# A change to a kernel

A Trainium2 kernel in Tile. Each change is traced through the code before it is run; then its result is given, and at the end why.

## The inputs

From the reference program:

~~~python
D_MODEL = 1024
BATCH = 1
SEQ = 256
DEPTH = 2
CHUNK = 64
Q_BLOCK = 128
EPS = 1e-6
A_HEADS = 8
A_NOPE = 64
A_ROPE = 32
A_VDIM = 64
A_QLORA = 256
A_KVLORA = 128
ROPE_THETA = 10000.0
B_HEADS = 4
B_DIM = 64
POOL_WINDOWS = (2, 4, 8, 16)
POOL_CH = 64
A_WIDTH = A_HEADS * A_VDIM
B_WIDTH = B_HEADS * B_DIM
C_WIDTH = len(POOL_WINDOWS) * POOL_CH
D_MIX = A_WIDTH + B_WIDTH + C_WIDTH
A_IN = A_QLORA + A_KVLORA + A_ROPE
B_IN = 3 * B_WIDTH
D_IN = A_IN + B_IN + C_WIDTH
N_GROUPS = 4
EXPERTS_PER_GROUP = 8
TOP_K_INNER = 2
D_EXPERT = 256
kernel_name = 'hybrid_mla_stickbreak_pool_hmoe'
_drawn_inputs = setup_inputs
def setup_inputs(seed: int = 0) -> dict:
    key = jax.random.key(seed)
    ks = jax.random.split(key, 20)
    L, D = DEPTH, D_MODEL
    def nrm(k, shape, fan_in):
        return jax.random.normal(k, shape, jnp.float32) * (fan_in ** -0.5)
    def gain(k, shape):
        return 1.0 + 0.02 * jax.random.normal(k, shape, jnp.float32)
    return {
        'x': jax.random.normal(ks[0], (BATCH, SEQ, D), jnp.float32),
        'norm1_g': gain(ks[1], (L, D)),
        'w_in': nrm(ks[2], (L, D, D_IN), D),
        'q_norm_g': gain(ks[3], (L, A_QLORA)),
        'w_uq': nrm(ks[4], (L, A_QLORA, A_HEADS * (A_NOPE + A_ROPE)), A_QLORA),
        'kv_norm_g': gain(ks[5], (L, A_KVLORA)),
        'w_ukv': nrm(ks[6], (L, A_KVLORA, A_HEADS * (A_NOPE + A_VDIM)), A_KVLORA),
        'pool_w': nrm(ks[7], (L, len(POOL_WINDOWS), POOL_CH, POOL_CH), POOL_CH),
        'pool_scale': gain(ks[8], (L, C_WIDTH)),
        'w_out': nrm(ks[9], (L, D_MIX, D), D_MIX),
        'norm2_g': gain(ks[10], (L, D)),
        'w_group': nrm(ks[11], (L, D, N_GROUPS), D),
        'b_group': 0.01 * jax.random.normal(ks[12], (L, N_GROUPS), jnp.float32),
        'w_expert': nrm(ks[13], (L, D, N_GROUPS * EXPERTS_PER_GROUP), D),
        'b_expert': 0.01 * jax.random.normal(ks[14], (L, N_GROUPS * EXPERTS_PER_GROUP), jnp.float32),
        'w_gate': nrm(ks[15], (L, N_GROUPS, EXPERTS_PER_GROUP, D, D_EXPERT), D),
        'w_up': nrm(ks[16], (L, N_GROUPS, EXPERTS_PER_GROUP, D, D_EXPERT), D),
        'w_down': nrm(ks[17], (L, N_GROUPS, EXPERTS_PER_GROUP, D_EXPERT, D), D_EXPERT),
        'final_g': gain(ks[18], (D,)),
    }
def setup_inputs(seed=0):
    import zlib
    import numpy as np
    out = dict(_drawn_inputs(seed))
    spreads = {}
    factors = {'q_norm_g': 8.0, 'kv_norm_g': 2.823, 'b_group': 3.026, 'final_g': 8.481, 'b_expert': 3.218}
    for name, (base, spread) in spreads.items():
        noise = np.random.default_rng([zlib.crc32(name.encode()), seed]).standard_normal(out[name].shape)
        drawn = base * np.exp(spread * noise) if base else spread * noise
        out[name] = __import__('jax').numpy.asarray(drawn.astype(out[name].dtype))
    for name, factor in factors.items():
        out[name] = (out[name] * factor).astype(out[name].dtype)
    return out
~~~

## The kernel

This version passes the check below.

~~~python
from collections import deque
from contextlib import ExitStack
import numpy as np
import concourse.bass as bass
import concourse.tile as tile
from concourse import mybir
F32 = mybir.dt.float32
I32 = mybir.dt.int32
U32 = mybir.dt.uint32
AF = mybir.ActivationFunctionType
OP = mybir.AluOpType
AX = mybir.AxisListType
L, S, D = 2, 256, 1024
NH, NE, CAP = 8, 32, 32
WIN = (2, 4, 8, 16)
EPS = 1e-6
BIG = 1e30
NSLOT = 22
NV = 57
TAIL = 4
SM_UK, SM_UV, SM_PW, SM_RT = 0, 512, 1024, 1280
class Ring:
    def __init__(self, nc, pool, n):
        self.nc = nc
        self.slots = [pool.tile([128, 2048], F32, name=f"ring{i}") for i in range(n)]
        self.idle = deque(range(n))
        self.reserve = 0
        self.stream = deque()
        self.live = {}
    def pump(self):
        while self.stream and len(self.idle) > self.reserve:
            name, src = self.stream.popleft()
            i = self.idle.popleft()
            self.nc.sync.dma_start(self.slots[i][:src.shape[0], :src.shape[1]], src)
            self.live[name] = i
            while self.stream and callable(self.stream[0]):
                self.stream.popleft()()
    def take(self, name):
        i = self.idle.popleft()
        self.reserve = max(0, self.reserve - 1)
        self.live[name] = i
        return self.slots[i]
    def get(self, name):
        return self.slots[self.live[name]]
    def drop(self, *names, hold=0):
        self.idle.extend(self.live.pop(n) for n in names)
        self.reserve += hold
        self.pump()
def v3(t, a, b, c0=0):
    return t[:, c0:c0 + a * b].rearrange("p (a b) -> p a b", a=a)
class Net:
    def __init__(self, tc, ctx, a):
        self.tc, self.nc, self.a = tc, tc.nc, a
        nc = self.nc
        big = ctx.enter_context(tc.tile_pool(name="big", bufs=1))
        cst = ctx.enter_context(tc.tile_pool(name="cst", bufs=1))
        self.sm = ctx.enter_context(tc.tile_pool(name="sm", bufs=2))
        psp = ctx.enter_context(tc.tile_pool(name="ps", bufs=1, space=bass.MemoryType.PSUM))
        ctx.enter_context(tc.manual_schedule())
        self.ps = psp.tile([128, 8, 512], F32, name="ps")
        self.x = big.tile([128, 2, D], F32, name="x")
        self.ss, self.xq = None, {}
        self.ring = r = Ring(nc, big, NSLOT)
        def load_x(q):
            return lambda: nc.sync.dma_start(self.x[:, :, q * 256:q * 256 + 256], a["x"][q])
        def w(l, k, *idx):
            for i in idx:
                r.stream.append((f"{k}{i}.{l}", a[k][l, i]))
        def we(l, g, *idx):
            for i in idx:
                r.stream.append((f"we{g * 12 + i}.{l}", a["we"][(l * 8 + g) * 12 + i]))
        load_x(0)()
        for k, q in (("wa", 1), ("wqk", 2)):
            w(0, k, 0)
            r.stream.append(load_x(q))
        r.stream.append(load_x(3))
        w(0, "wa", 1)
        w(0, "wqk", 1)
        for l in range(L):
            w(l, "wvu", 0, 1)
            r.stream.append((f"uq.{l}", a["uq"][l]))
            r.stream.append((f"sm.{l}", a["small"][l]))
            w(l, "wo", 3, 2, 0, 1)
            for g in range(8 - TAIL):
                we(l, g, *range(12))
            for g in range(8 - TAIL, 8):
                we(l, g, *range(8))
            for q in range(4):
                for g in range(8 - TAIL, 8):
                    we(l, g, 8 + q)
                if l + 1 < L:
                    w(l + 1, ("wa", "wqk", "wa", "wqk")[q], q // 2)
        r.stream.append(("fg", a["fg"]))
        r.reserve = 7
        c = lambda n, *s, dt=F32: cst.tile([128, *s], dt, name=n)
        self.vec = c("vec", L, NV)
        nc.scalar.dma_start(self.vec, a["vec"])
        self.tq = c("tq", 2, 256)
        self.tk = c("tk", 2, 64)
        self.band = c("band", 4, 160)
        self.mask = c("mask", 384)
        self.ident, self.ones, self.nones = c("ident", 128), c("ones", 128), c("nones", 128)
        self.ntri, self.lower = c("ntri", 128), c("lower", 128)
        self.iota, self.half = c("iota", 32), c("half", 4)
        g = nc.gpsimd
        g.memset(self.ones, 1.0)
        g.memset(self.nones, -1.0)
        g.memset(self.half, -0.5)
        g.affine_select(self.ident, self.ones, pattern=[[1, 128]], compare_op=OP.is_equal, fill=0.0,
                        base=0, channel_multiplier=-1)
        r.pump()
        g.affine_select(self.ntri, self.nones, pattern=[[-1, 128]], compare_op=OP.is_ge, fill=0.0,
                        base=0, channel_multiplier=1)
        g.affine_select(self.lower, self.ones, pattern=[[1, 128]], compare_op=OP.is_gt, fill=0.0,
                        base=0, channel_multiplier=-1)
        nc.scalar.dma_start(self.tk, a["tk"])
        nc.scalar.dma_start(self.tq[64:128, 0], a["tq"])
        nc.scalar.dma_start(self.tq[0:64, 1], a["tq"])
        g.memset(self.tq[0:64, 0], 96.0 ** -0.5)
        g.memset(self.tq[64:128, 1], 96.0 ** -0.5)
        g.memset(self.mask, 0.0)
        g.memset(self.mask[0:64, 64:128], -BIG)
        g.memset(self.mask[0:64, 320:384], -BIG)
        g.iota(self.iota, pattern=[[1, 32]], base=0, channel_multiplier=0,
               allow_small_or_imprecise_dtypes=True)
        nc.scalar.dma_start(self.band, a["band"])
    def mm(self, out, lhsT, rhs, start, stop):
        self.nc.tensor.matmul(out, lhsT, rhs, start=start, stop=stop, skip_group_check=True)
    def tr(self, out, in_):
        self.nc.tensor.transpose(out, in_, self.ident)
    def ev(self, eng, out, in_, scale=None):
        nc = self.nc
        if eng == "a":
            nc.scalar.activation(out, in_, AF.Copy, scale=1.0 if scale is None else scale)
        elif scale is None:
            nc.vector.tensor_copy(out, in_)
        else:
            nc.vector.tensor_scalar(out, in_, scale, None, op0=OP.mult)
    def squares(self, q, junk, engines="aa"):
        if q == 0:
            self.ss = self.sm.tile([128, 2, 4], F32, name="ss")
        for t in range(2):
            xs, acc = self.x[:, t, q * 256:q * 256 + 256], self.ss[:, t, q:q + 1]
            if engines[t] == "a":
                self.nc.scalar.activation(junk[:, t * 256:t * 256 + 256], xs, AF.Square, accum_out=acc)
            else:
                self.nc.vector.scalar_tensor_tensor(junk[:, t * 256:t * 256 + 256], xs, 1.0, xs, op0=OP.mult,
                                                    op1=OP.mult, accum_out=acc)
    def inv_rms(self, name):
        nc = self.nc
        s = self.sm.tile([128, 2], F32, name="s")
        r = self.sm.tile([128, 2], F32, name=name)
        nc.vector.tensor_reduce(s, self.ss, axis=AX.X, op=OP.add)
        nc.vector.tensor_scalar(s, s, 1.0 / D, EPS, op0=OP.mult, op1=OP.add)
        nc.gpsimd.tensor_tensor(r, s, self.half[:, 0:2], op=OP.pow)
        return r
    def transpose_x(self, xT, q, gain, bank):
        b = self.ps[:, bank]
        for i in range(2):
            for t in range(2):
                k = 2 * q + i
                self.tr(b[:, i * 256 + t * 128:i * 256 + t * 128 + 128], self.x[:, t, k * 128:k * 128 + 128])
        for i in range(2):
            self.ev("av"[i], xT[:, 2 * q + i], b[:, i * 256:i * 256 + 256], gain[:, 2 * q + i:2 * q + i + 1])
    def arrive(self, l, q):
        if q == 0:
            self.xT, self.cw = v3(self.ring.take("xT"), 8, 256), self.ring.take("cw")
        self.transpose_x(self.xT, q, self.vec[:, l, 0:8], 3)
        self.squares(q, self.cw)
    def project_in(self, l, q, part):
        ps, xv, mm = self.ps, self.xT, self.mm
        for i in range(2):
            k = 2 * q + i
            if part < 2:
                w = v3(self.ring.get(f"wa{k // 4}.{l}"), 4, 416)[:, k % 4]
                mm(ps[:, 4 + part, 0:416], xv[:, k, part * 128:part * 128 + 128], w, k == 0, k == 7)
            else:
                w = v3(self.ring.get(f"wqk{k // 4}.{l}"), 4, 512)[:, k % 4]
                for b in (2 * part - 4, 2 * part - 3):
                    mm(ps[:, b // 2, b % 2 * 256:b % 2 * 256 + 256], w[:, b * 128:b * 128 + 128], xv[:, k],
                       k == 0 and b % 2 == 0, k == 7)
        if q % 2 and part == 1:
            self.ring.drop(f"wa{q // 2}.{l}")
        if q % 2 and part == 3:
            self.ring.drop(f"wqk{q // 2}.{l}")
    def mixers(self, l):
        nc, ps, ring, vec = self.nc, self.ps, self.ring, self.vec
        sm, mm, ev, tr = self.sm, self.mm, self.ev, self.tr
        V, A, G = nc.vector, nc.scalar, nc.gpsimd
        nc.scalar.preload_act_table_set("natural_log_exp_and_others")
        xv, cw = self.xT, self.cw
        r1 = self.inv_rms("r1")
        dg = v3(cw, 2, 128, 1024)
        for t in range(2):
            V.tensor_scalar(dg[:, t], self.ident, r1[:, t:t + 1], None, op0=OP.mult)
        for t in range(2):
            mm(ps[:, 3, t * 128:t * 128 + 128], self.ones, dg[:, t], True, True)
        bw = ring.take("bw")
        rb, qk, dT = v3(bw, 2, 256), v3(bw, 4, 256, 512), v3(bw, 2, 256, 1536)
        A.activation(rb[:, 0], ps[:, 3, 0:256], AF.Copy, scale=0.125)
        A.activation(rb[:, 1], ps[:, 3, 0:256], AF.Copy)
        sq, s2 = sm.tile([128, 2, 2], F32, name="sq"), sm.tile([128, 2, 2], F32, name="s2")
        for t in range(2):
            A.activation(cw[:, 0:256], ps[:, 4 + t, 0:256], AF.Square, scale=r1[:, t:t + 1],
                         accum_out=sq[:, t, 0:1])
            A.activation(cw[:, 256:384], ps[:, 4 + t, 256:384], AF.Square, scale=r1[:, t:t + 1],
                         accum_out=sq[:, t, 1:2])
        V.tensor_scalar(sq[:, :, 0], sq[:, :, 0], 1.0 / 256, EPS, op0=OP.mult, op1=OP.add)
        V.tensor_scalar(sq[:, :, 1], sq[:, :, 1], 1.0 / 128, EPS, op0=OP.mult, op1=OP.add)
        G.tensor_tensor(s2, sq, self.half.rearrange("p (a b) -> p a b", a=2), op=OP.pow)
        V.tensor_tensor(s2, s2, r1[:, :, None].to_broadcast([128, 2, 2]), op=OP.mult)
        cn, krot = v3(cw, 2, 384), v3(cw, 2, 128, 768)
        cqT, ckT = v3(cw, 2, 256, 1024), cw[:, 1536:1792]
        kt = v3(cw, 4, 32, 1792)
        for t in range(2):
            p = ps[:, 4 + t]
            V.tensor_scalar(cn[:, t, 0:256], p[:, 0:256], s2[:, t, 0:1], None, op0=OP.mult)
            A.activation(cn[:, t, 256:384], p[:, 256:384], AF.Copy, scale=s2[:, t, 1:2])
            r = r1[:, t:t + 1]
            V.scalar_tensor_tensor(kt[:, 2 * t], p[:, 384:416], r, self.tk[:, t, 0:32], op0=OP.mult, op1=OP.mult)
            V.scalar_tensor_tensor(kt[:, 2 * t + 1, 0:16], p[:, 400:416], r, self.tk[:, t, 32:48],
                                   op0=OP.mult, op1=OP.mult)
            V.scalar_tensor_tensor(kt[:, 2 * t + 1, 16:32], p[:, 384:400], r, self.tk[:, t, 48:64],
                                   op0=OP.mult, op1=OP.mult)
            V.tensor_tensor(krot[:, t].rearrange("p (a b) -> p a b", a=4),
                            kt[:, 2 * t, None, :].to_broadcast([128, 4, 32]),
                            kt[:, 2 * t + 1, None, :].to_broadcast([128, 4, 32]), op=OP.add)
        for b in range(2):
            V.tensor_tensor(qk[:, 2 * b:2 * b + 2], v3(ps[:, b], 2, 256),
                            rb[:, b:b + 1].to_broadcast([128, 2, 256]), op=OP.mult)
        vt = ring.take("vt")
        va, vu = v3(vt, 2, 512), v3(vt, 2, 512, 1024)
        w = [v3(ring.get(f"wvu{i}.{l}"), 4, 512) for i in range(2)]
        def values_in(t):
            for k in range(8):
                mm(ps[:, 6 + t], xv[:, k, t * 128:t * 128 + 128], w[k // 4][:, k % 4], k == 0, k == 7)
        values_in(0)
        for t in range(2):
            for j in range(2):
                tr(ps[:, 4, j * 256 + t * 128:j * 256 + t * 128 + 128], cn[:, t, j * 128:j * 128 + 128])
            tr(ps[:, 5, t * 128:t * 128 + 128], cn[:, t, 256:384])
            tr(ps[:, 5, 256 + t * 128:256 + t * 128 + 128], krot[:, t])
        kT = ring.take("kT")
        kv = v3(kT, 8, 256)
        for j in range(2):
            ev("v", cqT[:, j], ps[:, 4, j * 256:j * 256 + 256], vec[:, l, 16 + j:17 + j])
        ev("v", ckT, ps[:, 5, 0:256], vec[:, l, 18:19])
        ev("a", kv[64:128, 0::2], ps[64:128, 5, None, 256:512].to_broadcast([64, 4, 256]))
        ev("a", kv[0:64, 1::2], ps[0:64, 5, None, 256:512].to_broadcast([64, 4, 256]))
        zb = ps[:, 0:4]
        for h in range(4):
            r, j = slice(64 * (h % 2), 64 * (h % 2) + 64), h // 2
            mm(zb[:, h, 0:256], qk[r, 2 + j, 0:128], qk[r, j], True, True)
            mm(zb[:, h, 256:384], qk[r, 2 + j, 128:256], qk[r, j, 128:256], False, True)
        az, sp = ring.take("az"), ring.take("sp")
        az, sp = v3(az, 4, 384), v3(sp, 4, 384)
        for h in (0, 2):
            hs = slice(h, h + 2)
            A.activation(az[:, hs], zb[:, hs, 0:384], AF.Abs)
            A.activation(az[:, hs], az[:, hs], AF.Exp, scale=-1.0)
            A.activation(az[:, hs], az[:, hs], AF.Ln, bias=1.0)
        for h in range(0, 4):
            V.scalar_tensor_tensor(sp[:, h], zb[:, h, 0:384], 0.0, az[:, h], op0=OP.max, op1=OP.add)
            d = sp[:, h].rearrange("p (b q) -> p b q", b=3)[:, 0::2]
            G.affine_select(d, d, pattern=[[0, 2], [1, 128]], compare_op=OP.is_gt, fill=0.0, base=0,
                            channel_multiplier=-1)
        ev("a", vu[:, 0], ps[:, 6], r1[:, 0:1])
        values_in(1)
        ev("a", vu[:, 1], ps[:, 7], r1[:, 1:2])
        ring.drop(f"wvu0.{l}", f"wvu1.{l}", "xT", hold=3)
        qT = ring.take("qT")
        qv = v3(qT, 8, 256)
        uq = ring.get(f"uq.{l}").rearrange("p (r h c) -> p r h c", r=2, h=8)
        small = ring.get(f"sm.{l}")
        for j in range(4):
            b = ps[:, 4 + j % 2]
            for e in range(2):
                for rc in range(2):
                    mm(b[:, e * 256:e * 256 + 256], uq[:, rc, 2 * j + e], cqT[:, rc], rc == 0, rc == 1)
            V.tensor_tensor(qv[:, 2 * j:2 * j + 2], v3(b, 2, 256), self.tq, op=OP.mult)
        ring.drop(f"uq.{l}")
        for j in range(2):
            b = ps[:, 6 + j]
            for e in range(2):
                c = SM_UK + (2 * j + e) * 128
                mm(b[:, e * 256:e * 256 + 256], small[:, c:c + 128], ckT, True, True)
            ev("a", kv[0:64, 4 * j:4 * j + 4:2], v3(b, 2, 256)[0:64])
            ev("v", kv[64:128, 4 * j + 1:4 * j + 4:2], v3(b, 2, 256)[64:128])
        for t in range(2):
            mm(ps[:, 4 + t], ckT[:, t * 128:t * 128 + 128], small[:, SM_UV:SM_UV + 512], True, True)
            ev("av"[t], va[:, t], ps[:, 4 + t])
        ring.drop("cw")
        for h in range(4):
            mm(zb[:, h, 0:384], self.ntri, sp[:, h], False, False)
            mm(zb[:, h, 128:256], self.nones, sp[:, h, 256:384], False, True)
        for h in (0, 2):
            A.activation(sp[:, h:h + 2], zb[:, h:h + 2, 0:384], AF.Exp)
        for h in range(4):
            d = sp[:, h].rearrange("p (b q) -> p b q", b=3)[:, 0::2]
            G.affine_select(d, d, pattern=[[0, 2], [1, 128]], compare_op=OP.is_gt, fill=0.0, base=0,
                            channel_multiplier=-1)
        mx = ring.take("mx")
        mv = v3(mx, 8, 256)
        for wi in range(4):
            o = ps[64 * (wi % 2):64 * (wi % 2) + 64, 6, wi // 2 * 256:wi // 2 * 256 + 256]
            u0, u1 = (vu[:, t, 256 + wi * 64:320 + wi * 64] for t in range(2))
            bd = self.band[:, wi]
            mm(o[:, 0:128], u0, bd[:, 0:128], True, True)
            mm(o[:, 144:256], u1, bd[:, 16:128], True, True)
            mm(o[:, 128:144], u1, bd[:, 144:160], True, False)
            mm(o[:, 128:144], u0, bd[:, 128:144], False, True)
        ev("v", dT, v3(ps[:, 6], 2, 256))
        for j in range(2):
            mm(ps[:, 7, j * 256:j * 256 + 256], small[:, SM_PW + j * 128:SM_PW + j * 128 + 128], dT[:, j], True, True)
        for j in range(2):
            ev("a", mv[:, 6 + j], ps[:, 7, j * 256:j * 256 + 256], vec[:, l, 19 + j:20 + j])
        pw = v3(ring.take("pw"), 5, 384)
        mxm, sums = sm.tile([128, 8, 2], F32, name="mxm"), sm.tile([128, 8, 2], F32, name="sums")
        def scores(h):
            b, s = ps[:, 4 + h % 2], pw[:, h % 3]
            mm(b[:, 0:128], qv[:, h, 0:128], kv[:, h, 0:128], True, True)
            mm(b[:, 128:384], qv[:, h, 128:256], kv[:, h], True, True)
            V.tensor_tensor(s, b[:, 0:384], self.mask, op=OP.add)
            V.tensor_reduce(mxm[:, h, 0:1], s[:, 0:128], axis=AX.X, op=OP.max, negate=True)
            V.tensor_reduce(mxm[:, h, 1:2], s[:, 128:384], axis=AX.X, op=OP.max, negate=True)
            A.activation(s[:, 0:128], s[:, 0:128], AF.Exp, bias=mxm[:, h, 0:1], accum_out=sums[:, h, 0:1])
            A.activation(s[:, 128:384], s[:, 128:384], AF.Exp, bias=mxm[:, h, 1:2], accum_out=sums[:, h, 1:2])
            V.reciprocal(sums[:, h], sums[:, h])
            V.tensor_scalar(s[:, 0:128], s[:, 0:128], sums[:, h, 0:1], None, op0=OP.mult)
            V.tensor_scalar(s[:, 128:384], s[:, 128:384], sums[:, h, 1:2], None, op0=OP.mult)
        def turn(h):
            s = pw[:, h % 3]
            for j in range(3):
                tr(ps[:, 6, j * 128:j * 128 + 128], s[:, j * 128:j * 128 + 128])
            ev("a", pw[:, 3 + h % 2], ps[:, 6, 0:384])
        def values(o, h, v, p):
            r = slice(64 * (h % 2), 64 * (h % 2) + 64)
            c = slice(h * 64, h * 64 + 64)
            mm(o[r, 0:256], v[:, 0, c], p[:, 0:256], True, False)
            mm(o[r, 128:256], v[:, 1, c], p[:, 256:384], False, True)
        scores(0)
        scores(1)
        for h in range(4):
            values(ps[:, 7, h // 2 * 256:h // 2 * 256 + 256], h, vu, sp[:, h])
        ev("a", mv[:, 4:6], v3(ps[:, 7], 2, 256))
        ring.drop("az", "sp", "bw", hold=2)
        po = ps[:, 0:4]
        def project(c, first=False, last=False):
            w = v3(ring.get(f"wo{c // 2}.{l}"), 2, 1024)[:, c % 2]
            for t in range(2):
                for n in range(2):
                    mm(po[:, 2 * t + n], mv[:, c, t * 128:t * 128 + 128], w[:, n * 512:n * 512 + 512], first, last)
            if c % 2:
                ring.drop(f"wo{c // 2}.{l}")
        project(6, True)
        turn(0)
        scores(2)
        turn(1)
        scores(3)
        project(7)
        for j in range(4):
            for h in (2 * j, 2 * j + 1):
                values(ps[:, 7, 0:256], h, va, pw[:, 3 + h % 2])
            ev("a", mv[:, j], ps[:, 7, 0:256])
            if j < 3:
                for h in (2 * j + 2, 2 * j + 3):
                    turn(h)
                    if h + 2 < 8:
                        scores(h + 2)
                project((4, 5, 0)[j])
        project(1)
        project(2)
        w = v3(ring.get(f"wo1.{l}"), 2, 1024)[:, 1]
        for n in range(2):
            for t in range(2):
                mm(po[:, 2 * t + n], mv[:, 3, t * 128:t * 128 + 128], w[:, n * 512:n * 512 + 512], False, True)
                xs = self.x[:, t, n * 512:n * 512 + 512]
                V.tensor_tensor(xs, xs, po[:, 2 * t + n], op=OP.add)
        ring.drop("mx", "pw", "qT", "kT", "vt", f"wo1.{l}")
    def route(self, l):
        nc, ps, ring, vec, sm = self.nc, self.ps, self.ring, self.vec, self.sm
        V, A, G = nc.vector, nc.scalar, nc.gpsimd
        T = lambda n, *s: sm.tile([128, *s], F32, name=n, bufs=1)
        tt, bc = V.tensor_tensor, lambda ap, n: ap[:, :, None].to_broadcast([128, 2, n])
        hn, xT = ring.take("hn"), ring.take("x2")
        hv, xv = v3(hn, 2, D), v3(xT, 8, 256)
        wr = v3(ring.get(f"sm.{l}"), 8, 36, SM_RT)
        for q in range(4):
            self.transpose_x(xT=xv, q=q, gain=vec[:, l, 8:16], bank=4 + q % 2)
            self.squares(q, hn, "av")
            if q:
                for k in (2 * q - 2, 2 * q - 1):
                    self.mm(ps[0:36, 6, 0:256], wr[:, k], xv[:, k], k == 0, False)
        for k in (6, 7):
            self.mm(ps[0:36, 6, 0:256], wr[:, k], xv[:, k], False, k == 7)
        r2 = self.inv_rms("r2")
        lT = sm.tile([36, 256], F32, name="lT", bufs=1)
        self.ev("a", lT, ps[0:36, 6, 0:256])
        lg = T("lg", 2, 40)
        G.memset(lg[:, :, 4:8], -BIG)
        for t in range(2):
            self.nc.tensor.transpose(ps[:, 7, t * 64:t * 64 + 36], lT[:, t * 128:t * 128 + 128],
                                     self.ident[0:36, 0:36])
        for t in range(2):
            V.scalar_tensor_tensor(lg[:, t, 8:40], ps[:, 7, t * 64 + 4:t * 64 + 36], r2[:, t:t + 1],
                                   vec[:, l, 25:57], op0=OP.mult, op1=OP.add)
            V.scalar_tensor_tensor(lg[:, t, 0:4], ps[:, 7, t * 64:t * 64 + 4], r2[:, t:t + 1],
                                   vec[:, l, 21:25], op0=OP.mult, op1=OP.add)
        g8, gi, e8, ei = T("g8", 2, 8), sm.tile([128, 2, 8], U32, name="gi"), T("e8", 2, 8), sm.tile(
            [128, 2, 8], U32, name="ei")
        ne, em, h, sel, comb, pos = T("ne", 2, 4), T("em", 2, 32), T("h", 2, 2, 32), T("sel", 2, 32), T(
            "comb", 2, 32), T("pos", 2, 32)
        for t in range(2):
            V.max(g8[:, t], lg[:, t, 0:8])
        for t in range(2):
            V.max_index(gi[:, t], g8[:, t], lg[:, t, 0:8])
        tt(ne, self.iota[:, None, 0:4].to_broadcast([128, 2, 4]), bc(gi[:, :, 0], 4), op=OP.not_equal)
        for t in range(2):
            V.scalar_tensor_tensor(em[:, t].rearrange("p (g e) -> p g e", g=4),
                                   ne[:, t, :, None].to_broadcast([128, 4, 8]), -BIG,
                                   lg[:, t, 8:40].rearrange("p (g e) -> p g e", g=4), op0=OP.mult, op1=OP.add)
        for t in range(2):
            V.max(e8[:, t], em[:, t])
        for t in range(2):
            V.max_index(ei[:, t], e8[:, t], em[:, t])
        for j in range(2):
            tt(h[:, j], self.iota[:, None, :].to_broadcast([128, 2, 32]), bc(ei[:, :, j], 32), op=OP.is_equal)
        tt(sel, h[:, 0], h[:, 1], op=OP.add)
        for t in range(2):
            self.mm(ps[:, 4, t * 32:t * 32 + 32], self.lower, sel[:, t], True, t == 0)
        self.mm(ps[:, 4, 32:64], self.ones, sel[:, 0], False, True)
        for t in range(2):
            self.mm(ps[:, 5, 0:32], self.ones, sel[:, t], t == 0, t == 1)
        ns = T("ns", 2, 32)
        V.tensor_scalar(ns, sel, -1e4, 1e4, op0=OP.mult, op1=OP.add)
        tt(pos, ns, v3(ps[:, 4], 2, 32), op=OP.add)
        st = {}
        self.place(0, st, pos)
        self.ev("a", hv[:, 0], self.x[:, 0], r2[:, 0:1])
        self.ev("a", hv[:, 1], self.x[:, 1], r2[:, 1:2])
        ring.drop("x2", f"sm.{l}", hold=2)
        dl, ex, w = T("dl", 2, 5), T("ex", 2, 5), T("w", 2, 4)
        tt(dl[:, :, 0:4], lg[:, :, 0:4], bc(g8[:, :, 0], 4), op=OP.subtract)
        tt(dl[:, :, 4], e8[:, :, 1], e8[:, :, 0], op=OP.subtract)
        A.activation(ex, dl, AF.Exp)
        nc.scalar.preload_act_table_set("silu_and_others")
        V.tensor_reduce(w[:, :, 0], ex[:, :, 0:4], axis=AX.X, op=OP.add)
        V.tensor_scalar(w[:, :, 1], ex[:, :, 4], 1.0, None, op0=OP.add)
        V.reciprocal(w[:, :, 0:2], w[:, :, 0:2])
        tt(w[:, :, 2], w[:, :, 0], w[:, :, 1], op=OP.mult)
        tt(w[:, :, 3], w[:, :, 2], ex[:, :, 4], op=OP.mult)
        for j in range(2):
            tt(h[:, j], h[:, j], bc(w[:, :, 2 + j], 32), op=OP.mult)
        tt(comb, h[:, 0], h[:, 1], op=OP.add)
        cm = sm.tile([128, 1], F32, name="cm")
        flag = sm.tile([128, 1], I32, name="flag")
        V.tensor_reduce(cm, ps[:, 5, 0:32], axis=AX.X, op=OP.max)
        V.tensor_copy(flag, cm)
        return hv, comb, pos, flag, st
    def place(self, g, st, pos):
        d = self.sm.tile([128, 2, 128], F32, name="d")
        for t in range(2):
            self.nc.vector.tensor_tensor(d[:, t].rearrange("p (e s) -> p e s", e=4),
                                         self.iota[:, None, :].to_broadcast([128, 4, 32]),
                                         pos[:, t, 4 * g:4 * g + 4, None].to_broadcast([128, 4, 32]),
                                         op=OP.is_equal)
        st[g] = [d]
    def experts(self, l, routed):
        nc, ps, ring, vec, sm, mm = self.nc, self.ps, self.ring, self.vec, self.sm, self.mm
        V, A, G = nc.vector, nc.scalar, nc.gpsimd
        hv, comb, pos, flag, st = routed
        tail = {}
        def gather(g):
            wk = ring.take(f"g{g}")
            xs = v3(wk, 8, 128)
            d = st[g][0]
            for n in range(2):
                for k in range(4 * n, 4 * n + 4):
                    for t in range(2):
                        mm(ps[:, n, k % 4 * 128:k % 4 * 128 + 128], hv[:, t, k * 128:k * 128 + 128], d[:, t],
                           t == 0, t == 1)
                V.tensor_tensor(xs[:, 4 * n:4 * n + 4], v3(ps[:, n], 4, 128),
                                vec[:, l, 8 + 4 * n:12 + 4 * n, None].to_broadcast([128, 4, 128]), op=OP.mult)
            for t in range(2):
                d4 = d[:, t].rearrange("p (e s) -> p e s", e=4)
                G.tensor_tensor(d4, d4, comb[:, t, 4 * g:4 * g + 4, None].to_broadcast([128, 4, 32]), op=OP.mult)
            st[g] += [xs, wk[:, 1024:2048]]
        def hidden(g):
            xs = st[g][1]
            for hf in range(2):
                w = [v3(ring.get(f"we{g * 12 + hf * 4 + j}.{l}"), 4, 512) for j in range(4)]
                for k in range(4):
                    for j in range(4):
                        mm(ps[32 * j:32 * j + 32, 2], xs[:, hf * 4 + k, 32 * j:32 * j + 32], w[j][:, k],
                           hf == 0 and k == 0, hf == 1 and k == 3)
                for j in range(4):
                    ring.drop(f"we{g * 12 + hf * 4 + j}.{l}")
            h = sm.tile([128, 256], F32, name="h", bufs=1)
            A.activation(h, ps[:, 2, 0:256], AF.Silu)
            V.tensor_tensor(h, h, ps[:, 2, 256:512], op=OP.mult)
            st[g].append(h)
        def turn(g, out):
            d, h = st[g][0], st[g][3]
            for t in range(2):
                self.tr(ps[:, 3, 256 + t * 128:256 + t * 128 + 128], d[:, t])
            for c in range(2):
                self.tr(ps[:, 3, c * 128:c * 128 + 128], h[:, c * 128:c * 128 + 128])
            V.tensor_copy(out, ps[:, 3])
            return out[:, 0:256], out[:, 256:512]
        def down(g, q, hT, out):
            w = ring.get(f"we{g * 12 + 8 + q}.{l}").rearrange("p (e c n) -> p e c n", e=4, c=2)
            for c in range(2):
                for j in range(4):
                    mm(out[32 * j:32 * j + 32], hT[:, c * 128 + 32 * j:c * 128 + 32 * j + 32], w[:, j, c],
                       c == 0, c == 1)
        def whole(g):
            ys = st[g][2]
            hT, dT = turn(g, sm.tile([128, 512], F32, name="hT"))
            for q in range(4):
                down(g, q, hT, ps[:, 4 + q // 2, q % 2 * 256:q % 2 * 256 + 256])
                if q % 2:
                    n = q // 2
                    self.ev("av"[n], ys[:, n * 512:n * 512 + 512], ps[:, 4 + n])
            ring.drop(*(f"we{g * 12 + 8 + q}.{l}" for q in range(4)))
            for t in range(2):
                for n in range(2):
                    mm(ps[:, 6 + n], dT[:, t * 128:t * 128 + 128], ys[:, n * 512:n * 512 + 512], True, True)
                    xs = self.x[:, t, n * 512:n * 512 + 512]
                    V.tensor_tensor(xs, xs, ps[:, 6 + n], op=OP.add)
            ring.drop(f"g{g}", hold=1)
        gather(0)
        for g in range(8):
            if g == 2:
                ring.reserve += 5
            if g == 8 - TAIL:
                tw = ring.take("tail")
            hidden(g)
            if g + 1 < 8:
                self.place(g + 1, st, pos)
                gather(g + 1)
            if g < 8 - TAIL:
                whole(g)
            else:
                i = g - 8 + TAIL
                tail[g] = turn(g, tw[:, i * 512:i * 512 + 512])
                ring.drop(f"g{g}", hold=1)
            if g == 3:
                self.overflow(l, routed)
        ring.drop("hn")
        nc.scalar.preload_act_table_set("natural_log_exp_and_others")
        for q in range(4):
            o, prev = v3(ps[:, 6], 2, 256), None
            def scatter(g, ys):
                for t in range(2):
                    mm(o[:, t], tail[g][1][:, t * 128:t * 128 + 128], ys, g == 8 - TAIL and t == 0, g == 7)
            for i, g in enumerate(range(8 - TAIL, 8)):
                b = ps[:, (2, 7)[i % 2], 0:256]
                down(g, q, tail[g][0], b)
                ring.drop(f"we{g * 12 + 8 + q}.{l}", hold=(i == 3 and l + 1 < L))
                ys = sm.tile([128, 256], F32, name="ys", bufs=2)
                self.ev("av"[i % 2], ys, b)
                if prev:
                    scatter(*prev)
                prev = (g, ys)
                if q and l + 1 < L:
                    self.project_in(l + 1, q - 1, i)
            scatter(*prev)
            xs = self.x[:, :, q * 256:q * 256 + 256]
            V.tensor_tensor(xs, xs, o, op=OP.add)
            if l + 1 < L:
                self.arrive(l + 1, q)
            else:
                self.leave(q)
        ring.drop("tail", hold=l + 1 < L)
        if l + 1 < L:
            for i in range(4):
                self.project_in(l + 1, 3, i)
    def overflow(self, l, routed):
        nc, ps, ring, mm = self.nc, self.ps, self.ring, self.mm
        V, A, we = nc.vector, nc.scalar, self.a["we"]
        hv, comb, pos, flag, _ = routed
        names = ("ohT", "og0", "og1", "od", "om")
        hT, g0, g1, dn, om = (ring.take(n) for n in names)
        hx, cw = v3(hT, 8, 256), v3(om, 2, 32)
        wd = dn.rearrange("p (q c n) -> p q c n", q=4, c=2)
        hd, fT, tmp = v3(om, 2, 256, 64), v3(om, 2, 256, 576), v3(om, 2, 32, 1088)
        count = nc.values_load(flag[0:1, 0:1], min_val=0, max_val=S)
        with self.tc.If(count > CAP):
            V.tensor_scalar(cw, pos, CAP - 0.5, None, op0=OP.is_ge)
            V.tensor_tensor(cw, cw, comb, op=OP.mult)
            for k in range(8):
                for t in range(2):
                    self.tr(ps[:, k % 2, t * 128:t * 128 + 128], hv[:, t, k * 128:k * 128 + 128])
                self.ev("av"[k % 2], hx[:, k], ps[:, k % 2, 0:256], self.vec[:, l, 8 + k:9 + k])
            with self.tc.For_i(0, 96, 12) as e0:
                for j in range(4):
                    for w, o in ((g0, j), (g1, 4 + j)):
                        nc.sync.dma_start(w, we[bass.ds(e0 + (l * 96 + o), 1)].rearrange("o p c -> (o p) c"))
                    for q in range(4):
                        nc.sync.dma_start(dn[:, q * 512:q * 512 + 512],
                                          we[bass.ds(e0 + (l * 96 + 8 + q), 1), :, j * 512:j * 512 + 512]
                                          .rearrange("o p c -> (o p) c"))
                    for t in range(2):
                        for k in range(8):
                            mm(ps[:, t], hx[:, k, t * 128:t * 128 + 128], v3((g0, g1)[k // 4], 4, 512)[:, k % 4],
                               k == 0, k == 7)
                        A.activation(hd[:, t], ps[:, t, 0:256], AF.Silu)
                        V.scalar_tensor_tensor(hd[:, t], hd[:, t], cw[:, t, j:j + 1], ps[:, t, 256:512],
                                               op0=OP.mult, op1=OP.mult)
                        for c in range(2):
                            self.tr(ps[:, 3, c * 256 + t * 128:c * 256 + t * 128 + 128],
                                    hd[:, t, c * 128:c * 128 + 128])
                    V.tensor_copy(fT, v3(ps[:, 3], 2, 256))
                    for t in range(2):
                        for n in range(2):
                            for c in range(2):
                                mm(ps[:, 4 + 2 * t + n], fT[:, c, t * 128:t * 128 + 128],
                                   wd[:, 2 * n:2 * n + 2, c], c == 0, c == 1)
                            xs = self.x[:, t, n * 512:n * 512 + 512]
                            V.tensor_tensor(xs, xs, ps[:, 4 + 2 * t + n], op=OP.add)
                V.tensor_copy(tmp[:, :, 0:28], cw[:, :, 4:32])
                V.tensor_copy(cw[:, :, 0:28], tmp[:, :, 0:28])
        ring.drop(*names, hold=1)
    def leave(self, q):
        nc, ps = self.nc, self.ps
        if q == 0:
            self.fb, self.y = self.ring.take("fb"), v3(self.ring.take("y"), 2, D)
            fg = self.ring.get("fg")
            for n in range(2):
                self.mm(ps[:, n], self.ones[0:1, :], fg[0:1, n * 512:n * 512 + 512], True, True)
                nc.scalar.activation(self.fb[:, n * 512:n * 512 + 512], ps[:, n], AF.Copy)
        c = slice(q * 256, q * 256 + 256)
        self.squares(q, self.fb[:, 1024:2048])
        nc.vector.tensor_tensor(self.y[:, :, c], self.x[:, :, c],
                                self.fb[:, None, c].to_broadcast([128, 2, 256]), op=OP.mult)
    def finish(self):
        nc, y = self.nc, self.y
        r = self.inv_rms("r3")
        for t in range(2):
            self.ev("va"[t], y[:, t], y[:, t], r[:, t:t + 1])
            (nc.sync, nc.scalar)[t].dma_start(self.a["out"][t], y[:, t])
def build(tc, a):
    with ExitStack() as ctx:
        n = Net(tc, ctx, a)
        n.arrive(0, 0)
        for q in range(4):
            if q < 3:
                n.arrive(0, q + 1)
            for i in range(4):
                n.project_in(0, q, i)
        for l in range(L):
            n.mixers(l)
            n.experts(l, n.route(l))
        n.finish()
def layout(x, norm1_g, w_in, q_norm_g, w_uq, kv_norm_g, w_ukv, pool_w, pool_scale, w_out, norm2_g, w_group,
           b_group, w_expert, b_expert, w_gate, w_up, w_down, final_g):
    o = {"x": x.reshape(2, 128, 4, 256).transpose(2, 1, 0, 3)}
    w = w_in.reshape(L, 2, 4, 128, 1440).transpose(0, 1, 3, 2, 4)
    o["wa"] = w[..., 0:416].reshape(L, 2, 128, 1664)
    o["wqk"] = w[..., 416:928].reshape(L, 2, 128, 2048)
    o["wvu"] = w[..., 928:1440].reshape(L, 2, 128, 2048)
    u = w_uq.reshape(L, 2, 128, NH, 96).transpose(0, 2, 1, 3, 4)
    nope, rope = u[..., 0:64], u[..., 64:96]
    swap = np.concatenate([rope[..., 16:], rope[..., :16]], -1)
    uq = np.concatenate([nope, rope, swap], -1)
    uq[:, :, :, 1::2] = np.concatenate([rope, swap, nope], -1)[:, :, :, 1::2]
    o["uq"] = uq.reshape(L, 128, 2048)
    kv = w_ukv.reshape(L, 128, NH, 128)
    pw = np.zeros((L, 128, 2, 128), np.float32)
    for i in range(4):
        s = slice(64 * (i % 2), 64 * (i % 2) + 64)
        pw[:, s, i // 2, s] = pool_w[:, i]
    rt = np.concatenate([w_group, w_expert], -1).reshape(L, 8, 128, 36).transpose(0, 2, 1, 3)
    o["small"] = np.concatenate([kv[..., :64].reshape(L, 128, 512), kv[..., 64:].reshape(L, 128, 512),
                                 pw.reshape(L, 128, 256), rt.reshape(L, 128, 288)], -1)
    wo = w_out.reshape(L, 4, 2, 128, D).transpose(0, 1, 3, 2, 4)
    o["wo"] = wo.reshape(L, 4, 128, 2048)
    gu = np.concatenate([w_gate.reshape(L, 8, 4, 2, 4, 128, 256), w_up.reshape(L, 8, 4, 2, 4, 128, 256)], -1)
    gu = gu.transpose(0, 1, 3, 2, 5, 4, 6).reshape(L, 8, 8, 128, 2048)
    dn = w_down.reshape(L, 8, 4, 2, 128, 4, 256).transpose(0, 1, 5, 4, 2, 3, 6).reshape(L, 8, 4, 128, 2048)
    o["we"] = np.concatenate([gu, dn], 2).reshape(L * 96, 128, 2048)
    cols = lambda v, n: v.reshape(L, n, 128).transpose(2, 0, 1)
    rows = lambda v: np.broadcast_to(v[None], (128,) + v.shape)
    o["vec"] = np.concatenate([cols(norm1_g, 8), cols(norm2_g, 8), cols(q_norm_g, 2), cols(kv_norm_g, 1),
                               cols(pool_scale, 2), rows(b_group), rows(b_expert)], -1)
    o["fg"] = final_g.reshape(1, D)
    inv = np.float32(10000.0) ** (-np.arange(0, 32, 2, dtype=np.float32) / np.float32(32))
    ang = np.arange(S, dtype=np.float32)[:, None] * inv[None, :]
    c, s = np.cos(ang), np.sin(ang)
    trig = np.concatenate([c, c, -s, s], -1)
    o["tk"] = trig.reshape(2, 128, 64).transpose(1, 0, 2)
    o["tq"] = trig.T * np.float32(96.0 ** -0.5)
    band = np.zeros((128, 4, 160), np.float32)
    p, q = np.arange(128)[:, None], np.arange(144)[None, :]
    for i, n in enumerate(WIN):
        inside = (q >= p) & (q < p + n)
        flat = inside * np.float32(1.0 / n) - (q == p)
        band[:, i, 0:144] = inside / np.minimum(q + 1, n) - (q == p)
        band[:, i, 144:160] = flat[:, 0:16]
    o["band"] = band
    return {k: np.ascontiguousarray(v, dtype=np.float32) for k, v in o.items()}
def kernel(**inputs):
    import concourse.bacc as bacc
    from concourse.bass_utils import run_bass_kernel_spmd
    arrays = layout(**{k: np.asarray(v) for k, v in inputs.items()})
    nc = bacc.Bacc("TRN2", target_bir_lowering=False, num_devices=1)
    a = {k: nc.dram_tensor("in_" + k, v.shape, F32, kind="ExternalInput").ap() for k, v in arrays.items()}
    a["out"] = nc.dram_tensor("out", (2, 128, D), F32, kind="ExternalOutput").ap()
    with tile.TileContext(nc) as tc:
        build(tc, a)
    r = run_bass_kernel_spmd(nc, [{"in_" + k: v for k, v in arrays.items()}], core_ids=[0])
    return np.asarray(r.results[0]["out"]).reshape(1, S, D)
~~~

## The check

Each version is built for the chip and then run in the instruction-level simulator with its race detector on. The run must end, and the outputs must be finite and agree with the reference within bounds. A version can fail by a data race, a semaphore race, a deadlock, NaN or inf, wrong values, a read of memory that it has not written, or a refusal by the build. The simulator fills memory that was never written with NaN and refuses most reads of bytes that still belong to an earlier tile. Tile gives a tile its slot at its first write; tiles of one tag take their slots in the order in which the code first writes them, while other ready work may be reordered; a deadlock over slots is found when the kernel is built.

## Change 1, to the kernel above

~~~diff
--- before.py
+++ after.py
@@ -90,11 +90,13 @@
                     we(l, g, 8 + q)
                 if l + 1 < L:
                     w(l + 1, ("wa", "wqk", "wa", "wqk")[q], q // 2)
-        r.stream.append(("fg", a["fg"]))
+                elif q == 0:
+                    r.stream.append(("fg", a["fg"]))
         r.reserve = 7
         c = lambda n, *s, dt=F32: cst.tile([128, *s], dt, name=n)
         self.vec = c("vec", L, NV)
         nc.scalar.dma_start(self.vec, a["vec"])
+        nc.scalar.preload_act_table_set("natural_log_exp_and_others")
         self.tq = c("tq", 2, 256)
         self.tk = c("tk", 2, 64)
         self.band = c("band", 4, 160)
@@ -102,6 +104,7 @@
         self.ident, self.ones, self.nones = c("ident", 128), c("ones", 128), c("nones", 128)
         self.ntri, self.lower = c("ntri", 128), c("lower", 128)
         self.iota, self.half = c("iota", 32), c("half", 4)
+        self.lT, self.pair = c("lT", 256), c("pair", 36)
         g = nc.gpsimd
         g.memset(self.ones, 1.0)
         g.memset(self.nones, -1.0)
@@ -113,17 +116,19 @@
                         base=0, channel_multiplier=1)
         g.affine_select(self.lower, self.ones, pattern=[[1, 128]], compare_op=OP.is_gt, fill=0.0,
                         base=0, channel_multiplier=-1)
-        nc.scalar.dma_start(self.tk, a["tk"])
-        nc.scalar.dma_start(self.tq[64:128, 0], a["tq"])
-        nc.scalar.dma_start(self.tq[0:64, 1], a["tq"])
+        g.dma_start(self.tk, a["tk"])
+        g.dma_start(self.tq[64:128, 0], a["tq"])
+        g.dma_start(self.tq[0:64, 1], a["tq"])
         g.memset(self.tq[0:64, 0], 96.0 ** -0.5)
         g.memset(self.tq[64:128, 1], 96.0 ** -0.5)
+        g.tensor_tensor(self.pair, self.ident[:, 0:36], self.ident[:, 64:100], op=OP.add)
+        g.memset(self.lT, 0.0)
         g.memset(self.mask, 0.0)
         g.memset(self.mask[0:64, 64:128], -BIG)
         g.memset(self.mask[0:64, 320:384], -BIG)
         g.iota(self.iota, pattern=[[1, 32]], base=0, channel_multiplier=0,
                allow_small_or_imprecise_dtypes=True)
-        nc.scalar.dma_start(self.band, a["band"])
+        g.dma_start(self.band, a["band"])
     def mm(self, out, lhsT, rhs, start, stop):
         self.nc.tensor.matmul(out, lhsT, rhs, start=start, stop=stop, skip_group_check=True)
     def tr(self, out, in_):
@@ -247,11 +252,14 @@
         ev("v", ckT, ps[:, 5, 0:256], vec[:, l, 18:19])
         ev("a", kv[64:128, 0::2], ps[64:128, 5, None, 256:512].to_broadcast([64, 4, 256]))
         ev("a", kv[0:64, 1::2], ps[0:64, 5, None, 256:512].to_broadcast([64, 4, 256]))
+        values_in(1)
         zb = ps[:, 0:4]
-        for h in range(4):
-            r, j = slice(64 * (h % 2), 64 * (h % 2) + 64), h // 2
-            mm(zb[:, h, 0:256], qk[r, 2 + j, 0:128], qk[r, j], True, True)
-            mm(zb[:, h, 256:384], qk[r, 2 + j, 128:256], qk[r, j, 128:256], False, True)
+        for j in range(2):
+            for k in range(2):
+                for h in (2 * j, 2 * j + 1):
+                    r = slice(64 * (h % 2), 64 * (h % 2) + 64)
+                    mm(zb[:, h, (0, 256)[k]:(256, 384)[k]], qk[r, 2 + j, k * 128:k * 128 + 128],
+                       qk[r, j, k * 128:256], k == 0, True)
         az, sp = ring.take("az"), ring.take("sp")
         az, sp = v3(az, 4, 384), v3(sp, 4, 384)
         for h in (0, 2):
@@ -265,7 +273,6 @@
             G.affine_select(d, d, pattern=[[0, 2], [1, 128]], compare_op=OP.is_gt, fill=0.0, base=0,
                             channel_multiplier=-1)
         ev("a", vu[:, 0], ps[:, 6], r1[:, 0:1])
-        values_in(1)
         ev("a", vu[:, 1], ps[:, 7], r1[:, 1:2])
         ring.drop(f"wvu0.{l}", f"wvu1.{l}", "xT", hold=3)
         qT = ring.take("qT")
@@ -299,23 +306,6 @@
             d = sp[:, h].rearrange("p (b q) -> p b q", b=3)[:, 0::2]
             G.affine_select(d, d, pattern=[[0, 2], [1, 128]], compare_op=OP.is_gt, fill=0.0, base=0,
                             channel_multiplier=-1)
-        mx = ring.take("mx")
-        mv = v3(mx, 8, 256)
-        for wi in range(4):
-            o = ps[64 * (wi % 2):64 * (wi % 2) + 64, 6, wi // 2 * 256:wi // 2 * 256 + 256]
-            u0, u1 = (vu[:, t, 256 + wi * 64:320 + wi * 64] for t in range(2))
-            bd = self.band[:, wi]
-            mm(o[:, 0:128], u0, bd[:, 0:128], True, True)
-            mm(o[:, 144:256], u1, bd[:, 16:128], True, True)
-            mm(o[:, 128:144], u1, bd[:, 144:160], True, False)
-            mm(o[:, 128:144], u0, bd[:, 128:144], False, True)
-        ev("v", dT, v3(ps[:, 6], 2, 256))
-        for j in range(2):
-            mm(ps[:, 7, j * 256:j * 256 + 256], small[:, SM_PW + j * 128:SM_PW + j * 128 + 128], dT[:, j], True, True)
-        for j in range(2):
-            ev("a", mv[:, 6 + j], ps[:, 7, j * 256:j * 256 + 256], vec[:, l, 19 + j:20 + j])
-        pw = v3(ring.take("pw"), 5, 384)
-        mxm, sums = sm.tile([128, 8, 2], F32, name="mxm"), sm.tile([128, 8, 2], F32, name="sums")
         def scores(h):
             b, s = ps[:, 4 + h % 2], pw[:, h % 3]
             mm(b[:, 0:128], qv[:, h, 0:128], kv[:, h, 0:128], True, True)
@@ -328,6 +318,25 @@
             V.reciprocal(sums[:, h], sums[:, h])
             V.tensor_scalar(s[:, 0:128], s[:, 0:128], sums[:, h, 0:1], None, op0=OP.mult)
             V.tensor_scalar(s[:, 128:384], s[:, 128:384], sums[:, h, 1:2], None, op0=OP.mult)
+        mx = ring.take("mx")
+        mv = v3(mx, 8, 256)
+        for wi in range(4):
+            o = ps[64 * (wi % 2):64 * (wi % 2) + 64, 6, wi // 2 * 256:wi // 2 * 256 + 256]
+            u0, u1 = (vu[:, t, 256 + wi * 64:320 + wi * 64] for t in range(2))
+            bd = self.band[:, wi]
+            mm(o[:, 0:128], u0, bd[:, 0:128], True, True)
+            mm(o[:, 144:256], u1, bd[:, 16:128], True, True)
+            mm(o[:, 128:144], u1, bd[:, 144:160], True, False)
+            mm(o[:, 128:144], u0, bd[:, 128:144], False, True)
+        ev("v", dT, v3(ps[:, 6], 2, 256))
+        pw = v3(ring.take("pw"), 5, 384)
+        mxm, sums = sm.tile([128, 8, 2], F32, name="mxm"), sm.tile([128, 8, 2], F32, name="sums")
+        scores(0)
+        scores(1)
+        for j in range(2):
+            mm(ps[:, 7, j * 256:j * 256 + 256], small[:, SM_PW + j * 128:SM_PW + j * 128 + 128], dT[:, j], True, True)
+        for j in range(2):
+            ev("a", mv[:, 6 + j], ps[:, 7, j * 256:j * 256 + 256], vec[:, l, 19 + j:20 + j])
         def turn(h):
             s = pw[:, h % 3]
             for j in range(3):
@@ -338,8 +347,6 @@
             c = slice(h * 64, h * 64 + 64)
             mm(o[r, 0:256], v[:, 0, c], p[:, 0:256], True, False)
             mm(o[r, 128:256], v[:, 1, c], p[:, 256:384], False, True)
-        scores(0)
-        scores(1)
         for h in range(4):
             values(ps[:, 7, h // 2 * 256:h // 2 * 256 + 256], h, vu, sp[:, h])
         ev("a", mv[:, 4:6], v3(ps[:, 7], 2, 256))
@@ -385,22 +392,23 @@
         hn, xT = ring.take("hn"), ring.take("x2")
         hv, xv = v3(hn, 2, D), v3(xT, 8, 256)
         wr = v3(ring.get(f"sm.{l}"), 8, 36, SM_RT)
+        def logits(q):
+            for p in range(2):
+                self.mm(ps[64 * p:64 * p + 36, 6, 0:256], wr[:, 2 * q + p], xv[:, 2 * q + p], q == 0, q == 3)
         for q in range(4):
             self.transpose_x(xT=xv, q=q, gain=vec[:, l, 8:16], bank=4 + q % 2)
             self.squares(q, hn, "av")
             if q:
-                for k in (2 * q - 2, 2 * q - 1):
-                    self.mm(ps[0:36, 6, 0:256], wr[:, k], xv[:, k], k == 0, False)
-        for k in (6, 7):
-            self.mm(ps[0:36, 6, 0:256], wr[:, k], xv[:, k], False, k == 7)
+                logits(q - 1)
+        logits(3)
         r2 = self.inv_rms("r2")
-        lT = sm.tile([36, 256], F32, name="lT", bufs=1)
-        self.ev("a", lT, ps[0:36, 6, 0:256])
+        lT = self.lT
+        self.ev("a", lT[0:36], ps[0:36, 6, 0:256])
+        self.ev("v", lT[64:100], ps[64:100, 6, 0:256])
         lg = T("lg", 2, 40)
         G.memset(lg[:, :, 4:8], -BIG)
         for t in range(2):
-            self.nc.tensor.transpose(ps[:, 7, t * 64:t * 64 + 36], lT[:, t * 128:t * 128 + 128],
-                                     self.ident[0:36, 0:36])
+            self.mm(ps[:, 7, t * 64:t * 64 + 36], lT[:, t * 128:t * 128 + 128], self.pair, True, True)
         for t in range(2):
             V.scalar_tensor_tensor(lg[:, t, 8:40], ps[:, 7, t * 64 + 4:t * 64 + 36], r2[:, t:t + 1],
                                    vec[:, l, 25:57], op0=OP.mult, op1=OP.add)
@@ -426,11 +434,8 @@
         for j in range(2):
             tt(h[:, j], self.iota[:, None, :].to_broadcast([128, 2, 32]), bc(ei[:, :, j], 32), op=OP.is_equal)
         tt(sel, h[:, 0], h[:, 1], op=OP.add)
-        for t in range(2):
-            self.mm(ps[:, 4, t * 32:t * 32 + 32], self.lower, sel[:, t], True, t == 0)
+        self.mm(ps[:, 4, 0:64], self.lower, sel.rearrange("p a b -> p (a b)"), True, False)
         self.mm(ps[:, 4, 32:64], self.ones, sel[:, 0], False, True)
-        for t in range(2):
-            self.mm(ps[:, 5, 0:32], self.ones, sel[:, t], t == 0, t == 1)
         ns = T("ns", 2, 32)
         V.tensor_scalar(ns, sel, -1e4, 1e4, op0=OP.mult, op1=OP.add)
         tt(pos, ns, v3(ps[:, 4], 2, 32), op=OP.add)
@@ -452,11 +457,7 @@
         for j in range(2):
             tt(h[:, j], h[:, j], bc(w[:, :, 2 + j], 32), op=OP.mult)
         tt(comb, h[:, 0], h[:, 1], op=OP.add)
-        cm = sm.tile([128, 1], F32, name="cm")
-        flag = sm.tile([128, 1], I32, name="flag")
-        V.tensor_reduce(cm, ps[:, 5, 0:32], axis=AX.X, op=OP.max)
-        V.tensor_copy(flag, cm)
-        return hv, comb, pos, flag, st
+        return hv, comb, pos, sel, st
     def place(self, g, st, pos):
         d = self.sm.tile([128, 2, 128], F32, name="d")
         for t in range(2):
@@ -468,7 +469,7 @@
     def experts(self, l, routed):
         nc, ps, ring, vec, sm, mm = self.nc, self.ps, self.ring, self.vec, self.sm, self.mm
         V, A, G = nc.vector, nc.scalar, nc.gpsimd
-        hv, comb, pos, flag, st = routed
+        hv, comb, pos, sel, st = routed
         tail = {}
         def gather(g):
             wk = ring.take(f"g{g}")
@@ -544,8 +545,14 @@
                 i = g - 8 + TAIL
                 tail[g] = turn(g, tw[:, i * 512:i * 512 + 512])
                 ring.drop(f"g{g}", hold=1)
+            if g == 1:
+                cm, flag = sm.tile([128, 1], F32, name="cm"), sm.tile([128, 1], I32, name="flag")
+                for t in range(2):
+                    mm(ps[:, 3, 0:32], self.ones, sel[:, t], t == 0, t == 1)
+                V.tensor_reduce(cm, ps[:, 3, 0:32], axis=AX.X, op=OP.max)
+                V.tensor_copy(flag, cm)
             if g == 3:
-                self.overflow(l, routed)
+                self.overflow(l, hv, comb, pos, flag)
         ring.drop("hn")
         nc.scalar.preload_act_table_set("natural_log_exp_and_others")
         for q in range(4):
@@ -575,10 +582,9 @@
         if l + 1 < L:
             for i in range(4):
                 self.project_in(l + 1, 3, i)
-    def overflow(self, l, routed):
+    def overflow(self, l, hv, comb, pos, flag):
         nc, ps, ring, mm = self.nc, self.ps, self.ring, self.mm
         V, A, we = nc.vector, nc.scalar, self.a["we"]
-        hv, comb, pos, flag, _ = routed
         names = ("ohT", "og0", "og1", "od", "om")
         hT, g0, g1, dn, om = (ring.take(n) for n in names)
         hx, cw = v3(hT, 8, 256), v3(om, 2, 32)
~~~

### Trace

1. Hunks in order.
- a. `fg` enters the ring stream after q=0 of the last layer's tail, not at the end.
- b. Extra table preload; new `cst` tiles `lT` [128,256] and `pair` [128,36].
- c. `tk`, `tq`, `band` DMAs move to gpsimd; `pair` and `lT` are initialised on gpsimd.
- d. `values_in(1)` (bank 7) moves up; `zb` matmuls (banks 0-3) are reordered.
- e. `scores(0)`, `scores(1)` (banks 4, 5) move before the pool-weight matmuls (bank 7).
- f. Logits split over `ps[0:36, 6]` and `ps[64:100, 6]`, then joined by a matmul with `pair`.
- g. Prefix matmul becomes one 64-column matmul; the count moves to `experts`, g==1, bank 3.
- h. `overflow` takes `flag` as an argument.

2. Hunk a, ring lookups. `leave(0)` runs `ring.take("fb")`, `ring.take("y")`, `ring.get("fg")` at q=0 of layer 1. The passing code needs `fg` live there with `fg` last in the stream, so the whole stream was pumped by then. The change permutes the last 13 entries: `fg`, then 12 `we` tiles. Each entry takes one slot, so the pump count at every point is the same and the slot sequence is unchanged. The q=0 tiles keep their positions. The q=1..3 tiles move one later and are fetched by `get` only after `leave(0)`, when everything is live. No `take` or `drop` changes relative order elsewhere: `mx` then `pw` as before, and the `hold=3` drop stays after both `values_in` calls. `take` cannot meet an empty `idle` where it did not before.

3. Hunks b, c. `self.pair` reads `ident[:, 0:36]` and `ident[:, 64:100]`, written by the earlier `affine_select` over all 128 columns. Both inputs are SBUF fp32 starting at partition 0, legal on gpsimd, and each Q7 core reads its own partitions. Result: `pair[p, c]` is 1 for p==c and for p==c+64, c<36. `g.memset(self.lT, 0.0)` covers all 128×256. The DMAs are plain fp32 copies into SBUF; `tq[64:128, 0]` and `tq[0:64, 1]` are disjoint from the memsets on `tq[0:64, 0]` and `tq[64:128, 1]`. Descriptor counts are at most a few hundred rows. Tile tracks the DMA-to-reader dependency whichever queue issues.

4. SBUF space, per partition. Ring 22×8192 = 180224; `x` 8192; `cst` about 456+2048+512+2560+1536+5×512+128+16 = 9816 before padding; `sm` roughly 2×(d 1024 + hT 2048 + ys 1024) + small tiles, about 12 KiB. Total near 205 KiB against about 208 KiB, so the growth is counted. `lT` adds 1024 to `cst`; the removed `sm` tile `lT` [36,256], bufs=1, reserved the same 1024 bytes. `pair` adds 144 bytes, 160 padded. `cm` and `flag` keep their names. Net growth is about 160 bytes; the exact limit and padding are not printed, so an overflow is unlikely but not excluded.

5. Hunk d, `values_in(1)`. It writes bank 7 with `k == 0` as start, reads `xv` and `w`, both still live. In layer 1 bank 7 last held a `down` result, evacuated to `ys` earlier. Between the new position and `ev("a", vu[:, 1], ps[:, 7], ...)` only banks 0-3 and 6 are touched, so the value survives.

6. Hunk d, `zb` loop.
- j=0,k=0,h=0: bank 0, cols 0:256, `qk[0:64, 2, 0:128]`, `qk[0:64, 0, 0:256]`, start.
- h=1: bank 1, rows 64:128, start.
- k=1,h=0: bank 0, cols 256:384, `qk[r, 2, 128:256]`, `qk[r, 0, 128:256]`, no start.
- j=1: the same on banks 2, 3.

Operands match the old ones. The Trainium skill, "PSUM — Partial Sum Buffer", states that a start matmul clears the bits of the whole bank on its quadrants, and a later matmul without start overwrites where they are clear. So 256:384 is overwritten, then the `ntri` and `nones` matmuls accumulate as before. Could two row tiles hit one bank, which that page warns of? Bank h only gets rows `64*(h%2)`; adjacent matmuls of different row tiles go to different banks. The first matmul now carries stop True, as the old first one did.

7. Hunk e. `scores` is defined before `pw`, `mxm`, `sums` exist, but is called after they are bound in the same scope. `scores(0)` writes bank 4, whose `va` result was evacuated by `ev("av"[t], va[:, t], ps[:, 4 + t])`; `qv` and `kv` are complete by then. Pool matmuls use `dT` (from bank 6, copied before) and write bank 7, both halves with start and no accumulation. `ev("a", mv[:, 6 + j], ...)` reads bank 7 before `values` overwrites it, in program order. `scores` touches neither `dT` nor `small`.

8. Hunk f, logits. q=0: k=0 into partitions 0:36 (quadrants 0, 1), k=1 into 64:100 (quadrants 2, 3), both start. Does the second start clear the first group's bits? The zero region is the bank times the quadrants written, 64..127 here, so the groups are independent. q=1,2,3 add k=2,4,6 to the first and 3,5,7 to the second; `logits(q - 1)` follows `transpose_x(q)`, so `xv[:, 2q+p]` is written. Start partition 64 is a legal column tile, and both are K=128, the same row tile.

9. Two evacuations: ScalarE reads `ps[0:36, 6]`, VectorE reads `ps[64:100, 6]`. Same bank, but different quadrants, and Tile serialises same-bank pairs of two engines within the one `ps` tensor. In and out start at the same partition, 0 or 64.

10. Join: `mm(ps[:, 7, t*64:t*64+36], lT[:, t*128:...], self.pair, True, True)`. out[tok, c] = lT[c, tok] + lT[c+64, tok], the sum of even and odd k. Rows 36:64 and 100:128 are read too, so they must be written. `g.memset(self.lT, 0.0)` writes them under the same tile, and nothing overwrites them in layer 1. The t=1 start clears bits only; columns 0:36 keep their data.

11. Hunk g, prefix. `sel` is [128,2,32] contiguous, so the rearrange gives [128,64]. One start matmul sets bits on columns 0:64; `ones @ sel[:, 0]` then adds onto 32:64. The sums equal the old ones.

12. Count at g==1. It follows `whole(1)`, whose `turn` ends with `V.tensor_copy(out, ps[:, 3])`; the new matmuls wait on that read. t=0 start, t=1 accumulates into 0:32. `turn(2)` overwrites bank 3 after `tensor_reduce`. `sel` has bufs=1 and is next written in the following `route`, after this read, so no slot cycle arises. `flag` is written at g==1 and bound when `overflow` runs at g==3, outside the `If`.

13. Weighing. No fault was followed to a failure. The riskiest new access is the 128-row read of `lT`, closed by `g.memset(self.lT, 0.0)`; next is the split group in bank 6, closed by the quadrant rule. Residual risk: the 160 extra bytes and a builder check not printed. The forecast is a pass.

Verdict before the run: it passes the check (chance of passing: 82 in 100).

### Result

The version passed the check.

## Why change 1 passed

A near version failed with a data race:

~~~text
PsumBankConflict: PSUM bank conflict (core 0): PE WRITE(ps_69) and the earlier PE WRITE(ps_69) both use PSUM bank 7, partitions 0-31, and nothing orders them: the earlier instruction is PE instruction #267 and engine PE is only synchronized with PE instructions through #266. PSUM collision: two Tensor Engine matmuls from different row tiles (stationary operands at SBUF partitions 0 and 64, tiling mode 64x128) write the same PSUM bank quadrant (partitions 0-127 and 0-127) without ordering. The PE array runs different row tiles of one tiling mode concurrently; on trn2 this is NRT error 1004 (PSUM_COLLISION) at 4 or more fp32 columns per matmul and silently wrong sums at 1-2 columns.
[cut]
~~~

From that version to this one:

~~~diff
--- before.py
+++ after.py
@@ -105,4 +105,5 @@
         self.ntri, self.lower = c("ntri", 128), c("lower", 128)
         self.iota, self.half = c("iota", 32), c("half", 4)
+        self.lT, self.pair = c("lT", 256), c("pair", 36)
         g = nc.gpsimd
         g.memset(self.ones, 1.0)
@@ -121,4 +122,6 @@
         g.memset(self.tq[0:64, 0], 96.0 ** -0.5)
         g.memset(self.tq[64:128, 1], 96.0 ** -0.5)
+        g.tensor_tensor(self.pair, self.ident[:, 0:36], self.ident[:, 64:100], op=OP.add)
+        g.memset(self.lT, 0.0)
         g.memset(self.mask, 0.0)
         g.memset(self.mask[0:64, 64:128], -BIG)
@@ -400,5 +403,5 @@
         logits(3)
         r2 = self.inv_rms("r2")
-        lT = sm.tile([128, 256], F32, name="lT", bufs=1)
+        lT = self.lT
         self.ev("a", lT[0:36], ps[0:36, 6, 0:256])
         self.ev("v", lT[64:100], ps[64:100, 6, 0:256])
@@ -406,8 +409,5 @@
         G.memset(lg[:, :, 4:8], -BIG)
         for t in range(2):
-            for p in range(2):
-                r = slice(64 * p, 64 * p + 36)
-                self.mm(ps[:, 7, t * 64:t * 64 + 36], lT[r, t * 128:t * 128 + 128], self.ident[r, 64 * p:64 * p + 36],
-                        p == 0, p == 1)
+            self.mm(ps[:, 7, t * 64:t * 64 + 36], lT[:, t * 128:t * 128 + 128], self.pair, True, True)
         for t in range(2):
             V.scalar_tensor_tensor(lg[:, t, 8:40], ps[:, 7, t * 64 + 4:t * 64 + 36], r2[:, t:t + 1],
~~~

The weakest point is the join of the two half-sums of the router logits. `logits` leaves even k in `ps[0:36, 6]` and odd k in `ps[64:100, 6]`, and these are copied to `lT[0:36]` and `lT[64:100]`.

The near version joined them with two matmuls per t, with stationary operands `lT[r, ...]` starting at partitions 0 and 64, both writing `ps[:, 7, t * 64:t * 64 + 36]`. Its message names bank 7, stationary operands at partitions 0 and 64, and tiling mode 64x128. It names no source line, but the code issues 266 matmuls and transposes before this loop in layer 0 (64 before `mixers`, 178 in it, 24 in `route`), so #267, counted from 1, is the `p == 0` matmul of t=0. No other matmul into bank 7 has a stationary operand at partition 64.

The rule is in the message and in the Trainium skill, "PSUM — Partial Sum Buffer": different row tiles of one tiling mode may run at once and must not write the same bank quadrant without ordering. Queue order on TensorE did not order them.

This version issues one matmul per t, `lT[:, t * 128:t * 128 + 128]` against `self.pair`. All 128 rows start at partition 0, so there is one row tile and the sum forms inside the contraction.

That matmul also reads rows 36:64 and 100:128 of `lT`, 28 + 28 rows that the copies never write. `g.memset(self.lT, 0.0)` writes them, and `pair` is zero on those rows. No run of this single matmul without the memset is shown. The pass is a simulator result; the chip was not run.

The trace in hindsight. Step 10 decided it: one matmul with `self.pair`, and `g.memset(self.lT, 0.0)` covering the 56 rows the copies skip. It did not say that the single 128-row operand keeps bank 7 to one row tile; that test was applied only in steps 6 and 8.

Step 5 holds as written: between `values_in(1)` and its evacuation, the `zb` matmuls and the ScalarE and VectorE work touch only banks 0-3 and 6, and bank 7 is untouched.

Step 4 rested on an unprinted limit and an estimated `sm` total. The result settles that doubt, and the unprinted builder check of step 13.

To carry over. Where a change splits a contraction into partition halves and joins them on TensorE, check the start partition of each stationary operand that writes one PSUM bank quadrant. If the join is a single 128-row matmul, check who writes the rows between the halves.
